# A change to a kernel

A Trainium2 kernel in Tile. Each change is traced through the code before it is run; then its result is given, and at the end why.

## The reference

~~~python
import jax, jax.numpy as jnp
from jax import lax
import numpy as np
D_MODEL = 2048
BATCH = 1
SEQ = 256
DEPTH = 1
GLA_HEADS = 4
GLA_DK = D_MODEL // (2 * GLA_HEADS)
GLA_DV = D_MODEL // GLA_HEADS
GLA_RANK = 16
GLA_TAU = 16.0
GLA_CHUNK = 64
FOX_HEADS = 8
FOX_DH = 128
FOX_BLOCK = 128
D_FF = 5632
CONV_W = 3
PLE_DIM = 256
LN_EPS = 1e-5
RMS_EPS = 1e-6
ALPHA = (2 * DEPTH) ** 0.25
BETA = (8 * DEPTH) ** -0.25
GLA_QK = GLA_HEADS * GLA_DK
GLA_V = GLA_HEADS * GLA_DV
FOX_W = FOX_HEADS * FOX_DH
SPLITS = (GLA_QK, GLA_QK, GLA_V, GLA_V, GLA_RANK,
          FOX_W, FOX_W, FOX_W, FOX_HEADS,
          D_MODEL, D_MODEL)
N_IN = sum(SPLITS)
kernel_name = "hybrid_gla_fox_gated_merge_deepnorm"
def layer_norm(x, g, b):
    xf = x.astype(jnp.float32)
    mu = jnp.mean(xf, -1, keepdims=True)
    var = jnp.mean(jnp.square(xf - mu), -1, keepdims=True)
    return ((xf - mu) * lax.rsqrt(var + LN_EPS) * g.astype(jnp.float32)
            + b.astype(jnp.float32)).astype(x.dtype)
def gla_chunked(q, k, v, log_a):
    B, S, H, DK = q.shape
    DV = v.shape[-1]
    n = S // GLA_CHUNK
    def to_chunks(t):
        return t.reshape(B, n, GLA_CHUNK, H, t.shape[-1]).transpose(1, 0, 3, 2, 4)
    qc, kc, vc, gc = (to_chunks(t) for t in (q, k, v, log_a))
    causal = jnp.tril(jnp.ones((GLA_CHUNK, GLA_CHUNK), bool))[:, :, None]
    def step(state, inp):
        qb, kb, vb, gb = inp
        bcum = jnp.cumsum(gb, axis=-2)
        inter = jnp.einsum('bhck,bhkv->bhcv', qb * jnp.exp(bcum), state)
        diff = bcum[..., :, None, :] - bcum[..., None, :, :]
        decay = jnp.exp(jnp.where(causal, diff, -jnp.inf))
        attn = jnp.einsum('bhtk,bhsk,bhtsk->bhts', qb, kb, decay)
        intra = jnp.einsum('bhts,bhsv->bhtv', attn, vb)
        blast = bcum[..., -1:, :]
        state = (jnp.exp(blast[..., 0, :])[..., None] * state
                 + jnp.einsum('bhsk,bhsv->bhkv', kb * jnp.exp(blast - bcum), vb))
        return state, inter + intra
    s0 = jnp.zeros((B, H, DK, DV), jnp.float32)
    _, o = lax.scan(step, s0, (qc, kc, vc, gc))
    return o.transpose(1, 0, 3, 2, 4).reshape(B, S, H, DV)
def fox_attention(q, k, v, log_f):
    B, S, H, Dh = q.shape
    nb = S // FOX_BLOCK
    c = jnp.cumsum(log_f, axis=1).transpose(0, 2, 1)
    qh = q.transpose(0, 2, 1, 3) * (Dh ** -0.5)
    kh = k.transpose(0, 2, 1, 3)
    vh = v.transpose(0, 2, 1, 3)
    qb = qh.reshape(B, H, nb, FOX_BLOCK, Dh).transpose(2, 0, 1, 3, 4)
    cb = c.reshape(B, H, nb, FOX_BLOCK).transpose(2, 0, 1, 3)
    pos_k = jnp.arange(S)
    def block(args):
        i, q_i, c_i = args
        pos_q = i * FOX_BLOCK + jnp.arange(FOX_BLOCK)
        s = (jnp.einsum('bhqd,bhkd->bhqk', q_i, kh)
             + c_i[..., :, None] - c[..., None, :])
        s = jnp.where(pos_k[None, :] <= pos_q[:, None], s, -jnp.inf)
        pr = jax.nn.softmax(s, axis=-1)
        return jnp.einsum('bhqk,bhkd->bhqd', pr, vh)
    o = lax.map(block, (jnp.arange(nb), qb, cb))
    return o.transpose(1, 0, 3, 2, 4).reshape(B, S, H, Dh)
def token_mixers(x, w_in, w_gla_lr, b_gla_lr, gla_norm_g, b_forget,
                 w_branch_gla, w_branch_fox, w_out):
    B, S, _ = x.shape
    f32 = jnp.float32
    proj = x @ w_in
    offsets = np.cumsum(SPLITS)[:-1].tolist()
    gq, gk, gv, gr, glr, fq, fk, fv, ff, ma, mb = jnp.split(proj, offsets, axis=-1)
    q = gq.reshape(B, S, GLA_HEADS, GLA_DK).astype(f32) * (GLA_DK ** -0.5)
    k = gk.reshape(B, S, GLA_HEADS, GLA_DK).astype(f32)
    v = gv.reshape(B, S, GLA_HEADS, GLA_DV).astype(f32)
    log_a = (jax.nn.log_sigmoid((glr @ w_gla_lr + b_gla_lr).astype(f32))
             / GLA_TAU).reshape(B, S, GLA_HEADS, GLA_DK)
    o = gla_chunked(q, k, v, log_a)
    o = o * lax.rsqrt(jnp.mean(o * o, -1, keepdims=True) + RMS_EPS) * gla_norm_g.astype(f32)
    o = (o.reshape(B, S, GLA_V) * jax.nn.silu(gr.astype(f32))).astype(x.dtype)
    y_gla = o @ w_branch_gla
    fqh = fq.reshape(B, S, FOX_HEADS, FOX_DH).astype(f32)
    fkh = fk.reshape(B, S, FOX_HEADS, FOX_DH).astype(f32)
    fvh = fv.reshape(B, S, FOX_HEADS, FOX_DH).astype(f32)
    log_f = jax.nn.log_sigmoid((ff + b_forget).astype(f32))
    of = fox_attention(fqh, fkh, fvh, log_f).reshape(B, S, FOX_W).astype(x.dtype)
    y_fox = of @ w_branch_fox
    merged = jax.nn.sigmoid(ma) * y_gla + jax.nn.sigmoid(mb) * y_fox
    return merged @ w_out
def causal_dwconv(h, w, b):
    S = h.shape[1]
    hp = jnp.pad(h, ((0, 0), (CONV_W - 1, 0), (0, 0)))
    y = b
    for j in range(CONV_W):
        y = y + hp[:, j:j + S, :] * w[j]
    return y
def conv_gated_mlp(x, w_gate, w_up, conv_w, conv_b, w_down):
    g = causal_dwconv(x @ w_gate, conv_w, conv_b)
    h = jax.nn.gelu(g) * (x @ w_up)
    return h @ w_down
def setup_inputs(seed: int = 0) -> dict:
    key = jax.random.key(seed)
    ks = jax.random.split(key, 24)
    f32 = jnp.float32
    def nrm(k, shape, scale):
        return jax.random.normal(k, shape, f32) * scale
    L = DEPTH
    return {
        "x": nrm(ks[0], (BATCH, SEQ, D_MODEL), 1.0),
        "p": nrm(ks[1], (DEPTH, BATCH, SEQ, PLE_DIM), 1.0),
        "w_in": nrm(ks[2], (L, D_MODEL, N_IN), D_MODEL ** -0.5),
        "w_gla_lr": nrm(ks[3], (L, GLA_RANK, GLA_QK), GLA_RANK ** -0.5),
        "b_gla_lr": nrm(ks[4], (L, GLA_QK), 0.1),
        "gla_norm_g": 1.0 + nrm(ks[5], (L, GLA_DV), 0.02),
        "b_forget": jax.random.uniform(ks[6], (L, FOX_HEADS), f32, 1.0, 5.0),
        "w_branch_gla": nrm(ks[7], (L, GLA_V, D_MODEL), GLA_V ** -0.5),
        "w_branch_fox": nrm(ks[8], (L, FOX_W, D_MODEL), FOX_W ** -0.5),
        "w_out": nrm(ks[9], (L, D_MODEL, D_MODEL), BETA * D_MODEL ** -0.5),
        "ln1_g": 1.0 + nrm(ks[10], (L, D_MODEL), 0.02),
        "ln1_b": nrm(ks[11], (L, D_MODEL), 0.02),
        "w_gate": nrm(ks[12], (L, D_MODEL, D_FF), D_MODEL ** -0.5),
        "w_up": nrm(ks[13], (L, D_MODEL, D_FF), D_MODEL ** -0.5),
        "conv_w": nrm(ks[14], (L, CONV_W, D_FF), CONV_W ** -0.5),
        "conv_b": nrm(ks[15], (L, D_FF), 0.02),
        "w_down": nrm(ks[16], (L, D_FF, D_MODEL), BETA * D_FF ** -0.5),
        "ln2_g": 1.0 + nrm(ks[17], (L, D_MODEL), 0.02),
        "ln2_b": nrm(ks[18], (L, D_MODEL), 0.02),
        "w_ple_gate": nrm(ks[19], (L, D_MODEL, D_MODEL), D_MODEL ** -0.5),
        "w_ple_proj": nrm(ks[20], (L, PLE_DIM, D_MODEL), BETA * PLE_DIM ** -0.5),
    }
def reference(x, p, w_in, w_gla_lr, b_gla_lr, gla_norm_g, b_forget,
              w_branch_gla, w_branch_fox, w_out, ln1_g, ln1_b,
              w_gate, w_up, conv_w, conv_b, w_down, ln2_g, ln2_b,
              w_ple_gate, w_ple_proj):
    for i in range(DEPTH):
        mix = token_mixers(x, w_in[i], w_gla_lr[i], b_gla_lr[i], gla_norm_g[i],
                           b_forget[i], w_branch_gla[i], w_branch_fox[i], w_out[i])
        x = layer_norm(ALPHA * x + mix, ln1_g[i], ln1_b[i])
        ffn = conv_gated_mlp(x, w_gate[i], w_up[i], conv_w[i], conv_b[i], w_down[i])
        x = layer_norm(ALPHA * x + ffn, ln2_g[i], ln2_b[i])
        x = x + jax.nn.sigmoid(x @ w_ple_gate[i]) * (p[i] @ w_ple_proj[i])
    return x
_drawn_inputs = setup_inputs
def setup_inputs(seed=0):
    import zlib
    import numpy as np
    out = dict(_drawn_inputs(seed))
    spreads = {}
    factors = {'w_gla_lr': 3.426,
     'b_gla_lr': 8.0,
     'gla_norm_g': 8.0,
     'ln1_g': 2.847,
     'ln1_b': 2.868,
     'conv_b': 8.0,
     'ln2_g': 2.95,
     'ln2_b': 2.962}
    for name, (base, spread) in spreads.items():
        noise = np.random.default_rng([zlib.crc32(name.encode()), seed]).standard_normal(out[name].shape)
        drawn = base * np.exp(spread * noise) if base else spread * noise
        out[name] = __import__('jax').numpy.asarray(drawn.astype(out[name].dtype))
    for name, factor in factors.items():
        out[name] = (out[name] * factor).astype(out[name].dtype)
    return out
~~~

## The kernel

This version passes the check below. Parts that the changes do not touch are left out, as marked.

~~~python
from contextlib import ExitStack
import numpy as np
import concourse.bass as bass
import concourse.tile as tile
from concourse import mybir
from concourse._compat import with_exitstack
F32 = mybir.dt.float32
F32R = mybir.dt.float32r
BF16 = mybir.dt.bfloat16
U8 = mybir.dt.uint8
AF = mybir.ActivationFunctionType
ALU = mybir.AluOpType
AX = mybir.AxisListType
PSUM = bass.MemoryType.PSUM
DRAM = bass.MemoryType.DRAM
P = 128
D = 2048
S = 256
DFF = 5632
NF = DFF // P
H = 4
DK = 256
FH = 8
TAU = 16.0
ALPHA = 2 ** 0.25
LN_EPS = 1e-5
RMS_EPS = 1e-6
NEG = -1.0e30
NS = 1048
GAPS = (96, 64, 80)
LO_SHIFT = 16
UA = (range(32, 136), range(224, 284))
P_STAT = 5000
P_LN1 = (4000, 2000)
P_LN2 = (4000, 1000)
PSM1 = 20
WO_ORDER = (tuple(range(8)), tuple(range(8)))
OUT_ORDER = ((0, 1, 3, 4, 5, 2, 6, 7), (0, 1, 3, 5, 2, 4, 6, 7))
GV_ORDER = ((0, 1, 2, 3, 4, 5, 7, 6),) * 2
GV_S = ((1, 2, 4, 5, 7),) * 2
GV_T = ((1, 2, 5, 7), (1, 2, 5, 7))
GR_T = ((1, 2, 5, 7), (1, 2, 5, 7))
GR_S = ((1, 2, 4, 5, 7),) * 2
X_S = (1, 2, 4, 5, 7)
WO_S = ((1, 2, 3, 4, 5), (1, 3, 5))
WO_C = (0, 6, 7)
DN_ORDER = (tuple(range(NF // 2)),
            tuple(range(NF // 2)))
DN_S = ((1, 3, 5, 6, 8, 9, 11, 12, 14, 15, 17, 18), (1, 3, 5, 6, 8, 9, 11, 12, 14, 15))
WO_T = ((1, 2, 3, 4, 5), (1, 3, 5))
DN_T = ((3, 6, 9, 12, 15, 18), (3, 6, 9, 12, 15))
PG_ORDER = (tuple(range(8)), tuple(range(8)))
PG_S = ((), (2, 3, 4))
PG_T = ((), (2, 3, 4))
AFF1 = ((0, 2, 3), (0, 2))
AFF2 = ((0, 2), (0, 2))
LN_ORDER = (1, 0, 3, 2)
GROWS = 96
OFF = dict(gq=0, gk=1024, gv=2048, gr=4096, glr=6144, fq=6160, fk=7184, fv=8208,
           ff=9232, ma=9240, mb=11288)
@with_exitstack
def tile_block(ctx: ExitStack, tc: tile.TileContext, wu, wfv, wpp, xT_in, x_in, pT_in, wlr,
               chan, gnorm, lng, ident_in, mask_in, cmask_in, out):
    nc = tc.nc
    cst = ctx.enter_context(tc.tile_pool(name="cst", bufs=1))
    ring = ctx.enter_context(tc.tile_pool(name="ring", bufs=5))
    def gap(n, cols):
        ctx.enter_context(tc.tile_pool(name=f"gap{n}", bufs=1)).tile([P, cols], F32, name=f"gap{n}")
    gap(0, GAPS[0])
    rhi = ctx.enter_context(tc.tile_pool(name="rhi", bufs=6))
    rlo = ctx.enter_context(tc.tile_pool(name="rlo", bufs=6))
    gap(1, GAPS[1])
    big = ctx.enter_context(tc.tile_pool(name="big", bufs=15))
    sm = ctx.enter_context(tc.tile_pool(name="sm", bufs=2))
    early = ctx.enter_context(ExitStack())
    ec = early.enter_context(tc.tile_pool(name="ec", bufs=1))
    gnb = ec.tile([P, 512], F32, name="gnb")
    first_ = ctx.enter_context(ExitStack())
    ec = first_.enter_context(tc.tile_pool(name="ec2", bufs=1))
    pmm = ctx.enter_context(tc.tile_pool(name="pmm", bufs=6, space=PSUM))
    pmx = ctx.enter_context(tc.tile_pool(name="pmx", bufs=2, space=PSUM))
    dr = ctx.enter_context(tc.tile_pool(name="dr", bufs=1, space=DRAM))
    def s8(shape, dt=F32, name=None):
        return big.tile(shape, dt, tag="S8", name=name)
    def t1(name):
        return sm.tile([P, 256], F32, tag="t1", bufs=6, name=name)
    def t2(name):
        return sm.tile([P, 512], F32, tag="t2", bufs=6, name=name)
    def mmtile(name):
        return pmm.tile([P, 512], F32, tag="mm", name=name)
    def mxtile(name):
        return pmx.tile([P, 512], F32, tag="mx", name=name)
    def copy(o, i, scale=1.0):
        return nc.scalar.activation(o, i, AF.Copy, bias=0.0, scale=scale)
    ctx.enter_context(tc.manual_schedule(engines={mybir.EngineType.SP}))
    nc.scalar.preload_act_table_set("natural_log_exp_and_others")
    warm = sm.tile([P, 512], BF16, tag="t1", bufs=6, name="warm")
# ... lines 98 to 102 left out
    NU = wu.shape[0]
    dn0 = NU - 16 - NF
    s_units = {b + nh * len(order[nh]) + i
               for b, order, sset in ((52, GV_ORDER, GV_S), (68, GV_ORDER, GR_S),
                                      (120, OUT_ORDER, WO_S), (dn0, DN_ORDER, DN_S),
                                      (NU - 16, PG_ORDER, PG_S))
               for nh in range(2) for i, n in enumerate(order[nh]) if n in sset[nh]}
    ready = {}
    parked = {b + nh * len(order[nh]) + order[nh].index(n): None
              for b, order, tset in ((52, GV_ORDER, GV_T), (68, GV_ORDER, GR_T), (120, OUT_ORDER, WO_T),
                                     (dn0, DN_ORDER, DN_T), (NU - 16, PG_ORDER, PG_T))
              for nh in range(2) for n in tset[nh]}
    parked = {u: i for i, u in enumerate(sorted(parked))}
    td = dr.tile([len(parked), P, 2048], F32, name="td")
    sd = dr.tile([len(DN_S[0]) // 2, P, 2048], F32, name="sd")
    hS = {}
    def lo_tile(u, name):
        o = 0 if any(u in r for r in UA) else LO_SHIFT
        return rlo.tile([P, 1152], F32R, tag="lo", name=f"lo{name}")[:, o:o + 1024]
    def differences(r0, r1, h, pinned=False):
        b12, b11, b22, b21 = r0[:, 0:512], r0[:, 512:1024], r1[:, 0:512], r1[:, 512:1024]
        sub = lambda o, a, b: nc.vector.tensor_tensor(o, a, b, ALU.subtract)
        if h == 0:
            i = sub(b11, b12, b11)
            if pinned:
                tc.keep_in_program_order(i)
            sub(b12, b12, b22)
        else:
            sub(b22, b22, b11)
            sub(b21, b21, b22)
    def park(w, i):
        for h in range(2):
            differences(w[:, 0:1024], w[:, 1024:2048], h, h == 0)
        nc.gpsimd.dma_start(td[i], w)
    def park_gen(units, lag, rest):
        for u in units:
            w = s8([P, 2048], name=f"td{parked[u]}")
            nc.sync.dma_start(w, wu[u])
            for _ in range(lag):
                yield
            park(w, parked[u])
            for _ in range(rest):
                yield
    def prep_s(u):
        r0, r1 = [ring.tile([P, 1024], F32, tag="raw", bufs=5, name=f"raw{u}_{h}")
                  for h in range(2)]
        b12, b11, b22, b21 = r0[:, 0:512], r0[:, 512:1024], r1[:, 0:512], r1[:, 512:1024]
        rt = (r0, r1)
        if u in parked:
            nc.sync.dma_start(b11, wu[u, :, 512:1024])
            nc.sync.dma_start(r1, wu[u, :, 1024:2048])
            w = s8([P, 2048], name=f"td{u}")
            nc.sync.dma_start(w, td[parked[u]])
            rt = (w[:, 0:1024], w[:, 1024:2048])
        else:
            for h, r in enumerate((r0, r1)):
                nc.sync.dma_start(r, wu[u, :, h * 1024:(h + 1) * 1024])
        if dn0 <= u < dn0 + NF:
            nh = (u - dn0) // (NF // 2)
            pair = DN_ORDER[nh][(u - dn0) % (NF // 2)]
            i = DN_S[0].index(pair)
            if i % 2 == 0:
                two = s8([P, 8, 256], F32R, name=f"hS{nh}_{pair}")
                nc.sync.dma_start(two.bitcast(F32), sd[i // 2].rearrange(
                    "p (i n) -> p i n", i=8))
                hS[nh, pair], hS[nh, DN_S[0][i + 1]] = two[:, 0:4], two[:, 4:8]
        def split(src, name, e=slice(0, 1024)):
            hi = rhi.tile([P, 1024], F32R, tag="hi", name=f"hi{u}_{name}")[:, e]
            lo = lo_tile(u, f"{u}_{name}")[:, e]
            copy(hi, src)
            nc.vector.tensor_tensor(lo, src, hi.bitcast(F32), ALU.subtract)
            return [(hi[:, o:o + 512], lo[:, o:o + 512]) for o in range(0, src.shape[1], 512)]
        x11, = split(b11, "b11", slice(512, 1024))
        x22, x21 = split(r1, "b2")
        if u not in parked:
            differences(r0, r1, 0)
        t3, t1_ = split(rt[0], "t13")
        if u not in parked:
            differences(r0, r1, 1)
        t2_, t4 = split(rt[1], "t24")
        ready[u] = [x11, x21, x22, t1_, t3, t2_, t4]
    def prep(pinned=False):
# ... lines 185 to 190 left out
        for h in range(2):
            raw = ring.tile([P, 1024], F32, tag="raw", bufs=5, name=f"raw{u}_{h}")
            nc.sync.dma_start(raw, wu[u, :, h * 1024:(h + 1) * 1024])
            hi = rhi.tile([P, 1024], F32R, tag="hi", name=f"hi{u}_{h}")
            copy(hi, raw)
            lo = lo_tile(u, f"{u}_{h}")
            i = nc.vector.tensor_tensor(lo, raw, hi.bitcast(F32), ALU.subtract)
            if pinned:
                tc.keep_in_program_order(i)
            his.append(hi)
            los.append(lo)
        ready[u] = (his, los)
    def unit(ahead=3):
        u = n_used[0]
        n_used[0] += 1
        while n_prep[0] < min(NU, u + ahead):
            prep()
        return ready.pop(u)
    xT = [s8([P, 4, 512], F32R, name=f"xT{g}") for g in range(4)]
    def load_x(g, k0, k1, step=2):
        for k in range(k0, k1, step):
            e = slice(k, k + step)
            raw = t2("xraw").rearrange("p (k t) -> p k t", t=S)[:, 0:step, :]
            nc.sync.dma_start(raw, xT_in[:, 4 * g + k:4 * g + k + step, :])
            copy(xT[g][:, e, 0:256], raw)
            nc.vector.tensor_tensor(xT[g][:, e, 256:512], raw,
                                    xT[g][:, e, 0:256].bitcast(F32), ALU.subtract)
    chn = cst.tile([P, chan.shape[1]], F32, name="chn")
# ... lines 219 to 222 left out
    ident = cst.tile([P, P], F32, name="ident")
    mask = ec.tile([P, 8, 256], U8, name="mask")
    cmask = ec.tile([P, 256], F32, name="cmask")
    reset = ec.tile([P, 256], F32, name="reset")
    ones = ec.tile([P, P], F32R, name="ones")
    gSt = ec.tile([P, 256], F32R, name="gSt")
    mhalf = cst.tile([P, 1], F32, name="mhalf")
# ... lines 230 to 233 left out
    def load_consts():
        nc.sync.dma_start(ident, ident_in)
        nc.sync.dma_start(chn, chan)
        nc.sync.dma_start(cmask, cmask_in)
    def load_consts2():
        nc.sync.dma_start(gnb, gnorm.broadcast_to([P, 512]))
        for i in range(2):
            maskf = ring.tile([P, 4, 256], F32, tag="raw", bufs=5, name=f"maskf{i}")
            nc.sync.dma_start(maskf, mask_in[:, 8 * i:8 * i + 8, :].rearrange(
                "p (l t) n -> p l (t n)", t=2))
            nc.gpsimd.tensor_copy(mask[:, 4 * i:4 * i + 4, :], maskf)
    def w_unit(ps, hi, lo, act, kts, first, last, hoff=0, tick=None):
        n = len(kts)
        for i, kt in enumerate(kts):
            a = act[kt // 4]
            w0 = (hoff + i) * P
            nc.tensor.matmul(ps, lhsT=hi[i // 8 if hoff == 0 else 0][:, w0 % 1024:w0 % 1024 + P],
                             rhs=a[:, kt % 4, :], start=first and i == 0, stop=False)
            nc.tensor.matmul(ps[:, 256:512],
                             lhsT=lo[i // 8 if hoff == 0 else 0][:, w0 % 1024:w0 % 1024 + P],
                             rhs=a[:, kt % 4, 0:256], start=False, stop=last and i == n - 1)
            if tick is not None:
                tick(i)
    def w_phase(ps, hi, lo, act, t, kts, part=slice(None)):
        p4 = ps.rearrange("p (s t n) -> p s t n", s=2, t=2)
        for kt in kts[part]:
            a = act[kt // 4][:, kt % 4, :]
            w = slice(kt % 8 * P, kt % 8 * P + P)
            nc.tensor.matmul(p4[:, :, t, :], lhsT=hi[kt // 8][:, w],
                             rhs=a.rearrange("p (s t n) -> p s t n", s=2, t=2)[:, :, t, :],
                             start=t == 0 and kt == kts[0], stop=False)
            if t == 1:
                nc.tensor.matmul(ps[:, 256:512], lhsT=lo[kt // 8][:, w], rhs=a[:, 0:256],
                                 start=False, stop=kt == kts[-1])
    def comb(ps, o, scale=1.0):
        tmp = t1("tmp")
        copy(tmp, ps[:, 256:512], scale)
        a = ps[:, 0:256]
        if len(o.shape) == 3:
            a, tmp = [v.rearrange("p (t n) -> p t n", t=2) for v in (a, tmp)]
        if scale == 1.0:
            nc.vector.tensor_tensor(o, a, tmp, ALU.add)
        else:
            nc.vector.scalar_tensor_tensor(o, a, scale, tmp, ALU.mult, ALU.add)
# ... lines 278 to 291 left out
    def pull(n, gens=mixers):
        for _ in range(n):
            while gens:
                try:
                    next(gens[0])
                    break
                except StopIteration:
                    gens.pop(0)
# ... lines 300 to 304 left out
        def mm(i, w, toks, cs=(0, 1), part=None):
            for j in range(2):
                kt = 2 * i + j
                x_mm(banks, (w[0][j], w[1][j]), act[kt // 4][:, kt % 4, :], toks,
                     kt == 0, kt == K - 1, cs, part)
# ... lines 310 to 315 left out
        def tail_mm(t, c, i):
            mm(n - tail + i, us[i], (t,), (c,))
            if i == tail - 1:
                evac(t, c, banks[t][c][0])
# ... lines 320 to 332 left out
    def log_sigmoid(z, o, m, n):
        az = t2("az")
        nc.scalar.activation(az[:m, :n], z, AF.Abs, bias=0.0, scale=1.0)
        nc.scalar.activation(az[:m, :n], az[:m, :n], AF.Exp, bias=0.0, scale=-1.0)
        nc.scalar.activation(az[:m, :n], az[:m, :n], AF.Ln, bias=1.0, scale=1.0)
        nc.vector.scalar_tensor_tensor(o, z, 0.0, az[:m, :n], ALU.min, ALU.subtract)
# ... lines 339 to 341 left out
    def fv_prep(u, hs=(0, 1), his=None, los=None, between=None):
        his, los = his or [], los or []
        for h in hs:
            raw = ring.tile([P, NS], F32, tag="raw", bufs=5, name=f"fvraw{u}_{h}")
# ... lines 346 to 358 left out
    held = [ring.tile([P, NS], F32, tag="raw", bufs=5, name=f"held{i}") for i in range(3)]
    for r in held:
        nc.gpsimd.memset(r[:, 0:1], 0.0)
    def release(i, lo):
        nc.gpsimd.tensor_copy(held[i][:, 0:1], lo[:, 0:1].bitcast(F32))
# ... lines 364 to 424 left out
    cd = dr.tile([FH, 256], F32, name="cd")
# ... lines 426 to 434 left out
    zl = sm.tile([FH, 1], F32, tag="zl", bufs=1, name="zl")
# ... lines 436 to 441 left out
    ct = sm.tile([P, 2 * FH], F32, tag="ct", bufs=1, name="ct")
    zc_ = ec.tile([FH, 256], F32, name="zc")
    nc.vector.tensor_copy(zc_, zf[:, :256])
    def fox_columns():
        pct = mxtile("pct")
        for t in range(2):
            nc.tensor.transpose(pct[:, 8 * t:8 * t + FH], zc_[:, t * P:t * P + P],
                                ident[:FH, :FH])
        copy(ct, pct[:, 0:2 * FH])
    gb = s8([P, H, 512], name="gb")
    gt = sm.tile([P, H, 2, 1], F32, tag="gt", bufs=1, name="gt")
# ... lines 453 to 475 left out
    def gates_gen():
        for h in range(H):
            gla_gates(h)
            yield
        fox_columns()
    mixers.append(gates_gen())
    ofT = [s8([P, 4, 512], F32R, name=f"ofT{i}") for i in range(2)]
    def fox_gen():
        lgs, sts, ptss = {}, {}, {}
        halves = ((256, 128), (0, 256))
        def logits(h):
# ... lines 487 to 497 left out
            st = sts[h] = sm.tile([P, 8], F32, tag="fst", name="fst")
            nc.vector.tensor_reduce(st[:, 0:1], lg[:, 256:384], AX.X, ALU.max, negate=True)
            nc.vector.tensor_reduce(st[:, 1:2], lg[:, 0:256], AX.X, ALU.max, negate=True)
        def softmax(h):
            lg, st = lgs[h], sts.pop(h)
            for t, (o, n) in enumerate(halves):
                nc.scalar.activation(lg[:, o:o + n], lg[:, o:o + n], AF.Exp,
                                     bias=st[:, t:t + 1], scale=1.0,
                                     accum_out=st[:, 2 + t:3 + t])
            nc.vector.reciprocal(st[:, 4:6], st[:, 2:4])
            for t, (o, n) in enumerate(halves):
                nc.vector.tensor_scalar(lg[:, o:o + n], lg[:, o:o + n], st[:, 4 + t:5 + t],
                                        None, ALU.mult)
        def turn(h):
            lg = lgs.pop(h)
            pt = mxtile(f"pt{h}")
            for i, d in enumerate((1, 2, 0)):
                nc.tensor.transpose(pt[:, d * P:d * P + P], lg[:, i * P:i * P + P], ident)
            pts = ptss[h] = t2("pts")[:, 0:384]
            copy(pts, pt[:, 0:384])
        def values(h):
            pts = ptss.pop(h)
            po = mmtile(f"po{h}")
            nc.tensor.matmul(po[:, 0:256], lhsT=fv[:, 0, h * P:h * P + P], rhs=pts[:, 0:256],
                             start=True, stop=False)
            nc.tensor.matmul(po[:, 128:256], lhsT=fv[:, 1, h * P:h * P + P],
                             rhs=pts[:, 256:384], start=False, stop=True)
            dst = ofT[h // 4][:, h % 4, :]
            copy(dst[:, 0:256], po[:, 0:256])
            nc.vector.tensor_tensor(dst[:, 256:512], po[:, 0:256],
                                    dst[:, 0:256].bitcast(F32), ALU.subtract)
# ... lines 529 to 537 left out
    stored = [u for u in parked if 52 <= u < 84]
    parks = [park_gen(stored[:4], 2, 1)]
# ... lines 540 to 556 left out
    def a_gen():
        nc.gpsimd.memset(at_all, 0.0)
        def diag(h):
            q, k = gq[:, h, :], gk[:, h, :]
            pr = t2("pr")
            nc.vector.tensor_tensor(pr, q, k, ALU.mult)
            pr4 = pr.rearrange("p (t c n) -> p t c n", t=2, c=2)
            ps = t1("prs").rearrange("p (t n) -> p t n", t=2)
            nc.vector.tensor_tensor(ps, pr4[:, :, 0, :], pr4[:, :, 1, :], ALU.add)
            phl = sm.tile([P, 2, 2, P], F32R, tag="t2", bufs=6, name="phl")
            copy(phl[:, 0], ps)
            nc.vector.tensor_tensor(phl[:, 1], ps, phl[:, 0].bitcast(F32), ALU.subtract)
            return phl
        def diag_put(h, phl):
            pa = mxtile(f"pa{h}")
            for i in range(2):
                nc.tensor.matmul(pa[:, 0:256], lhsT=ones, rhs=phl[:, i], start=i == 0,
                                 stop=i == 1)
            nc.vector.copy_predicated(at[h][:, 0:256], mask[:, 0, :], pa[:, 0:256])
        def level(h, lev):
            q, k, b = gq[:, h, :], gk[:, h, :], gb[:, h, :]
            L = 1 << lev
# ... lines 579 to 606 left out
        def level_put(h, lev):
            A = at[h]
# ... lines 609 to 638 left out
    parks = [park_gen(stored[4:8], 2, 0), park_gen(stored[8:], 2, 0)]
# ... lines 640 to 655 left out
    ofd = dr.tile([2, P, 2048], F32, name="ofd")
    for i in range(2):
        nc.gpsimd.dma_start(ofd[i], ofT[i].rearrange("p k t -> p (k t)").bitcast(F32))
    def cell(o, i):
        return o[:, i, 0:P], o[:, i, P:256]
    def s_sums(y):
        a11, a21, a12, a22 = [y[:, k, t * P:t * P + P] for k in range(2) for t in range(2)]
        v = t2("sums").rearrange("p (i t) -> p i t", t=P)
        for i, a, b, op in ((0, a21, a22, ALU.add), (2, a21, a11, ALU.subtract),
                            (1, v[:, 0], a11, ALU.subtract), (3, a12, v[:, 1], ALU.subtract)):
            nc.vector.tensor_tensor(v[:, i], a, b, op)
        return v
# ... lines 668 to 682 left out
    def s_half(nm, nh, order, sset, cl, st, zof, ev, tail=0, mid={}, end=None, ahead=3,
               residual=True, fine=None):
        if nh == 0:
            C = [[mmtile(f"{nm}0_{t}{c}") for c in range(2)] for t in range(2)]
            p1, p5 = [mmtile(f"{nm}0_p{i}") for i in (1, 5)]
            p6 = p7 = None
        else:
            C = [[f(f"{nm}1_{t}{c}") for c in range(2)] for t, f in enumerate((mxtile, mmtile))]
# ... lines 691 to 697 left out
        done = {}
        def mm(ps, x, w, e=slice(0, 512)):
            k = done[id(ps)] = done.get(id(ps), 0) + 1
            nc.tensor.matmul(ps[:, e], lhsT=x, rhs=w, start=k == 1,
                             stop=k == total.get(id(ps), 3 * ns))
        def classic(pair, w, toks=(0, 1), cs=(0, 1)):
            for j in range(2):
                for t in toks:
                    ah, al = cl(pair, j, t)
                    for x, v in ((ah, w[0][j]), (ah, w[1][j]), (al, w[0][j])):
                        for c in cs:
                            mm(C[t][c], x, v[:, c * 512:c * 512 + 512])
        def strassen(pair, ops):
            nonlocal p6, p7
            if p6 is None:
                p6, p7 = [mxtile(f"{nm}0_p{i}") for i in (6, 7)]
            prods = (p1, C[0][0], C[0][1], p5, p7, p6, C[1][0])
            for ps, i, (hi, lo) in zip(prods, left, ops):
                ah, al = st(pair, i)
                for x, v in ((ah, hi), (ah, lo), (al, hi)):
                    mm(ps, x, v)
# ... lines 719 to 747 left out
        def tail_mm(t, c, i):
            classic(order[n - tail + i], us[i], (t,), (c,))
            if i == tail - 1:
                ev(t, c, C[t][c])
# ... lines 752 to 776 left out
    def x_sums(pairs):
        for i, pair in pairs:
# ... lines 779 to 782 left out
            elif i == 3:
                w = ec.tile([P, 2, 512], F32R, tag="vh", name="xS3")
                ws = [w.rearrange("p j (i n) -> p (j i) n", i=2)]
            else:
                ws = [sm.tile([P, 2, 256], F32R, tag="t2", bufs=6, name=f"xS{i}{j}")
                      for j in range(2 if i == 2 else 1)]
                if i == 4:
                    w = ec.tile([P, 512], F32R, tag="vl", name="xS4")
                    ws.append(w.rearrange("p (i n) -> p i n", i=2))
            m = 4 // len(ws)
            xS[pair] = [ws[j // m][:, j % m, :] for j in range(4)]
            y = t2("xy").rearrange("p (k t) -> p k t", t=S)
            nc.sync.dma_start(y, xT_in[:, 2 * pair:2 * pair + 2, :])
            v = s_sums(y)
            for j, w in enumerate(ws):
# ... lines 798 to 802 left out
    def x_cl(pair, j, t):
        kt = 2 * pair + j
        a = xT[kt // 4][:, kt % 4, :]
        return a[:, t * P:t * P + P], a[:, 256 + t * P:256 + t * P + P]
    def x_st(pair, i):
        if i < 3:
            return x_cl(pair, (0, 1, 1)[i], (0, 0, 1)[i])
        o = xS[pair][i - 3]
        return o[:, 0:P], o[:, P:256]
    def q_unit(ps, act, k, first, last, tick=None):
        hi, lo = unit()
        def part(i, t):
            kt = 4 * k + i
            o = act[kt // 4][:, kt % 4, :]
            ah, al = o[:, t * P:t * P + P], o[:, 256 + t * P:256 + t * P + P]
            h, l = [w[i // 2][:, i % 2 * 512:i % 2 * 512 + 512] for w in (hi, lo)]
            for j, (x, v) in enumerate(((ah, h), (ah, l), (al, h))):
                nc.tensor.matmul(ps[t], lhsT=x, rhs=v, start=first and i == 0 and j == 0,
                                 stop=last and i == 3 and j == 2)
# ... lines 822 to 829 left out
    def merge_gate(n, tick=None):
        q, k = n // 4, n % 4
        if k == 0:
            psm[q] = [mmtile(f"psm{q}{t}") for t in range(2)]
        q_unit(psm[q], xT, k, k == 0, k == 3, tick)
        if k < 3:
            return
        if q % 2 == 0:
            sg[q // 2] = s8([P, 2, 1024], name=f"sg{q // 2}")
        for t, ps in enumerate(psm.pop(q)):
            nc.scalar.activation(sg[q // 2][:, t, q % 2 * 512:q % 2 * 512 + 512], ps, AF.Tanh,
                                 bias=0.0, scale=0.5)
    for n in range(PSM1):
        pull(1, parks)
        if n == PSM1 - 6:
            mixers.append(x_sums(list(enumerate(X_S))[:3]))
        merge_gate(n, lambda i: pull(1, levels) if (4 * n + i) * 25 // (4 * PSM1)
                   != (4 * n + i + 1) * 25 // (4 * PSM1) else None)
        pull(1)
# ... lines 849 to 853 left out
    ec = early.enter_context(tc.tile_pool(name="ec3", bufs=1))
    mixers.append(x_sums(list(enumerate(X_S))[3:]))
    while mixers:
        pull(1)
    vg = [s8([P, 2, 2, 512], name=f"vg{h}") for h in range(H)]
    for nh in range(2):
        def ev_v(t, c, ps, nh=nh):
            z = vg[2 * nh + c][:, 0, t, :]
            with tc.high_priority(P_STAT):
                nc.vector.tensor_tensor(z, z, ps, ALU.add)
        s_half("gv", nh, GV_ORDER[nh], GV_S[nh], x_cl, x_st, lambda t, g: vg[g][:, 0, t, :], ev_v,
               residual=False)
    def gate(z, src):
        th = t2("th")
        nc.scalar.activation(th, src, AF.Tanh, bias=0.0, scale=0.5)
        nc.vector.scalar_tensor_tensor(th, th, 1.0, src, ALU.add, ALU.mult)
        nc.vector.scalar_tensor_tensor(z, th, 0.5, gnb, ALU.mult, ALU.mult)
    for nh in range(2):
        def ev_r(t, c, ps, nh=nh):
            z = vg[2 * nh + c][:, 1, t, :]
            with tc.high_priority(P_STAT):
                nc.vector.tensor_tensor(z, z, ps, ALU.add)
            if 2 * nh + c == 0:
                gate(z, z)
        s_half("gr", nh, GV_ORDER[nh], GR_S[nh], x_cl, x_st, lambda t, g: vg[g][:, 1, t, :], ev_r,
               residual=False)
    oT = [None] * H
    def o_gen():
        parts, ogs = {}, {}
        def split(h):
            vh = ec.tile([P, 2, 512], F32R, tag="vh", name=f"vh{h}")
            copy(vh, vg[h][:, 0])
            vl = [ec.tile([P, 512], F32R, tag="vl", name=f"vl{h}"),
                  sm.tile([P, 512], F32R, tag="t2", bufs=6, name="vl1")]
# ... lines 888 to 891 left out
            ah, al = [sm.tile([P, 384], F32R, tag="t2", bufs=6, name=n) for n in ("ath", "atl")]
# ... lines 893 to 895 left out
        def product(h):
            vs, ah, al = parts.pop(h)
            for t in range(2):
# ... lines 899 to 905 left out
                st = sm.tile([P, 2], F32, tag="gst", name="gst")
# ... lines 907 to 914 left out
        def turn(h):
            oT[h] = s8([P, 4, 512], F32R, name=f"oT{h}")
            for t in range(2):
                og = ogs.pop((h, t))
                pt = mxtile(f"gt{h}_{t}")
                for i in range(4):
                    nc.tensor.transpose(pt[:, i * P:i * P + P], og[:, i * P:i * P + P], ident)
                split_T(pt, oT[h], t)
        def gates(h):
            for t in range(2):
                gate(vg[h][:, 1, t, :], vg[h][:, 1, t, :])
# ... lines 926 to 928 left out
                if r == 0 and 0 <= h < H and (h or f is not gates):
                    f(h)
            yield
    def split_T(pt, dst, t):
        p3 = pt.rearrange("p (k t) -> p k t", t=P)
        hi = dst[:, :, t * P:t * P + P]
        copy(hi, p3)
        nc.vector.tensor_tensor(dst[:, :, 256 + t * P:256 + t * P + P], p3,
                                hi.bitcast(F32), ALU.subtract)
    mixers.append(o_gen())
    for n in range(PSM1, 32):
        if n in (26, 28):
            i = n // 2 - 13
            ofT[i] = s8([P, 4, 512], F32R, name=f"ofTr{i}")
            nc.sync.dma_start(ofT[i].rearrange("p k t -> p (k t)").bitcast(F32), ofd[i])
        merge_gate(n, lambda i: pull(1) if i % 2 == 0 and 2 * n + i // 2 > 2 * PSM1 + 2 else None)
    while mixers:
        pull(1)
    early.close()
    late = ctx.enter_context(tc.tile_pool(name="late", bufs=1))
    mC, mS = {}, {}
    parks = [park_gen([u for u in parked if 120 <= u < 136], 2, 1)]
    def turn_pair(pair):
        z = sg[pair // 4]
        o = pair % 4 * 256
        pt = mxtile(f"mt{pair}")
        for k in range(2):
            for t in range(2):
                nc.tensor.transpose(pt[:, (2 * k + t) * P:(2 * k + t + 1) * P],
                                    z[:, t, o + k * P:o + k * P + P], ident)
        p3 = pt.rearrange("p (k t) -> p k t", t=S)
        if pair not in WO_C:
            yp = t2("yp")
            copy(yp, pt)
            mS[pair] = sums(yp.rearrange("p (k t) -> p k t", t=S), f"mS{pair}", 0.5,
                            pair not in WO_S[1])
            return
        i = WO_C.index(pair)
        if i % 2 == 0:
            mC[i // 2] = s8([P, 4, 512], F32R, name=f"mC{i // 2}")
        dst = mC[i // 2][:, i % 2 * 2:i % 2 * 2 + 2, :]
        copy(dst[:, :, 0:256], p3, 0.5)
        nc.vector.scalar_tensor_tensor(dst[:, :, 256:512], p3, 0.5,
                                       dst[:, :, 0:256].bitcast(F32), ALU.mult, ALU.subtract)
    for q in range(4):
# ... lines 974 to 976 left out
        for k in range(4):
            q_unit(psa, oT, k, k == 0, k == 3)
            pull(1, parks)
            if q and k in (1, 2):
                turn_pair(2 * q - 3 + k)
# ... lines 982 to 984 left out
        for k in range(2):
            q_unit(psb, ofT, k, k == 0, k == 1)
            pull(1, parks)
        for t in range(2):
            nc.vector.scalar_tensor_tensor(zb[t], zb[t], 1.0, psb[t], ALU.add, ALU.mult)
            nc.vector.tensor_tensor(za[t], za[t], zb[t], ALU.add)
    x1d = dr.tile([2, P, 2048], F32, name="x1d")
    ppd = dr.tile([2, P, 1024], F32, name="ppd")
    def ln_steps(zof, stats, t, act_out, gb_, cg, cb, nm, prio, aff):
        mv = sm.tile([P, 8], F32, tag="mv", name="mv")
        started = []
        def stat():
            with tc.high_priority(P_STAT):
                nc.vector.bn_aggr(mv[:, 0:2], stats[t])
                nc.vector.tensor_scalar(mv[:, 2:3], mv[:, 1:2], LN_EPS, None, ALU.add)
                nc.gpsimd.tensor_tensor(mv[:, 3:4], mv[:, 2:3], mhalf, ALU.pow)
                nc.vector.tensor_scalar(mv[:, 4:5], mv[:, 0:1], -1.0, mv[:, 3:4],
                                        ALU.mult, ALU.mult)
        def norm(g):
            e = slice(g * 512, g * 512 + 512)
            zc = zof(t, g)
            with tc.high_priority(prio):
                if g in aff:
                    i = nc.vector.scalar_tensor_tensor(zc, zc, mv[:, 0:1], gb_[0][:, e],
                                                       ALU.subtract, ALU.mult)
                    if started and nm == "l2":
                        tc.keep_in_program_order(i)
                    started.append(g)
                    nc.vector.scalar_tensor_tensor(zc, zc, mv[:, 3:4], gb_[1][:, e],
                                                   ALU.mult, ALU.add)
# ... lines 1015 to 1038 left out
        return stat, norm, turn
    def out_proj(nh, tail, mid, end=None):
        def cl(pair, j, t):
            if pair not in WO_C:
                return cell(mS[pair], ((0, 7), (1, 2))[j][t])
            i = WO_C.index(pair)
            a = mC[i // 2][:, i % 2 * 2 + j, :]
            return a[:, t * P:t * P + P], a[:, 256 + t * P:256 + t * P + P]
        def ev(t, c, ps):
            zc = z1of(t, 2 * nh + c)
            with tc.high_priority(P_STAT):
                nc.vector.tensor_tensor(zc, zc, ps, ALU.add)
                if tail:
                    nc.vector.bn_stats(st1[t][:, 2 * nh + c, :], zc)
        s_half("wo", nh, OUT_ORDER[nh], WO_S[nh], cl, lambda pair, i: cell(mS[pair], i), z1of, ev,
               tail, mid, end)
    def affine(zof, gb_, after, done):
        for t in range(2):
            for g in [g for g in range(4) if g not in done[t]]:
                zc = zof(t, g)
                for b, op in zip(gb_, (ALU.mult, ALU.add)):
                    tc.keep_in_program_order(nc.vector.tensor_tensor(
                        zc, zc, b[:, g * 512:g * 512 + 512], op))
                    yield
            after(t)
    def load_gain(li, i):
        g = s8([P, 2048], name=f"lnb{li}{i}")
        nc.sync.dma_start(g, lng[2 * li + i].broadcast_to([P, 2048]))
        gain[li].append(g)
    def ple_prep(half):
        w = [s8([P, 2048], F32R, name=f"pw{half}{i}") for i in range(2)]
        pt_ = s8([P, 2, 512], F32R, name=f"pTs{half}")
        pTs = [pt_[:, k, :] for k in range(2)]
        for k in range(2):
            raw = ring.tile([P, 1024], F32, tag="raw", bufs=5, name=f"praw{half}{k}")
            nc.sync.dma_start(raw, wpp[half, :, k * 1024:k * 1024 + 1024])
            o = slice(k * 1024, k * 1024 + 1024)
            copy(w[0][:, o], raw)
            nc.vector.tensor_tensor(w[1][:, o], raw, w[0][:, o].bitcast(F32), ALU.subtract)
        pT = t2("pTr").rearrange("p (k t) -> p k t", t=S)
        nc.sync.dma_start(pT, pT_in)
        for k in range(2):
            copy(pTs[k][:, 0:256], pT[:, k, :])
            nc.vector.tensor_tensor(pTs[k][:, 256:512], pT[:, k, :],
                                    pTs[k][:, 0:256].bitcast(F32), ALU.subtract)
        return w, pTs
    def ple_proj(half, w, pTs):
        banks = [[[mmtile(f"pp{half}{t}{c}")] for c in range(2)] for t in range(2)]
        for k in range(2):
            o = slice(k * 1024, k * 1024 + 1024)
            x_mm(banks, (w[0][:, o], w[1][:, o]), pTs[k], (0, 1), k == 0, k == 1)
        return banks
    z1 = [s8([P, 2048], name=f"z1{t}") for t in range(2)]
    st1 = [sm.tile([P, 4, 6], F32, tag=f"st1{t}", bufs=1, name=f"st1{t}") for t in range(2)]
    gain = [[], []]
    def z1of(t, g):
        return z1[t][:, g * 512:g * 512 + 512]
    def load_z1():
        for t in range(2):
            nc.sync.dma_start(z1[t], x_in[t])
    def stats1():
        for t in range(2):
            for g in range(2):
                nc.vector.bn_stats(st1[t][:, g, :], z1of(t, g))
    x1T = []
    pq, first = [], []
    def end1(tail_mm):
        x1T.extend(s8([P, 4, 512], F32R, name=f"x1T{g}") for g in range(4))
        with tc.manual_schedule(engines={mybir.EngineType.PE}):
            pb = [[[mmtile(f"pp0{t}{c}")] for c in range(2)] for t in range(2)]
            ps, us = [], []
            def proj(k, t):
                o = slice(k * 1024, k * 1024 + 1024)
                w, pTs = pq[0]
                x_mm(pb, (w[0][:, o], w[1][:, o]), pTs[k], (t,), k == 0, k == 1)
            def put(t):
                for c in range(2):
                    o = t2("ppo")
                    tc.keep_in_program_order(copy(o, pb[t][c][0]))
                    nc.gpsimd.dma_start(ppd[t, :, c * 512:c * 512 + 512], o)
            kts = [4 * g + i for g in LN_ORDER for i in range(4)]
            def phase0(i, part):
                if i == len(us):
                    us.append(unit())
                    ps.append(mmtile(("psg0", "psu0", "psg1")[i]))
                w_phase(ps[i], *us[i], x1T, 0, kts, part)
            def phase1(j):
                for i in range(3):
                    w_phase(ps[i], *us[i], x1T, 1, kts, slice(4 * j, 4 * j + 4))
            for c in range(2):
                for i in range(2):
                    tail_mm(0, c, i)
            G = LN_ORDER
# ... lines 1132 to 1151 left out
            put(0)
            for g in G[:2]:
                norm1(g)
            proj(1, 1)
            for i in range(3):
                phase0(i, slice(0, 12))
                turn1(G[i])
                if i == 0:
                    put(1)
                    for g in G[2:]:
                        norm1(g)
            for i in range(3):
                phase0(i, slice(12, 16))
            for j in range(4):
                phase1(j)
                if j == 1:
                    turn1(G[3])
            first.extend(ps)
    def begin_out():
        for pair in (6, 7):
            turn_pair(pair)
        load_z1()
    out_proj(0, 0, {0: begin_out, 2: lambda: pq.append(ple_prep(0)),
                    5: lambda: load_gain(0, 0)})
    out_proj(1, 2, {3: lambda: load_gain(0, 1), 4: stats1}, end1)
    mixers.append(affine(z1of, gain[0], lambda t: nc.gpsimd.dma_start(x1d[t], z1[t]), AFF1))
    tc.keep_in_program_order(nc.scalar.preload_act_table_set("gelu_apprx_tanh_and_others"))
    late.tile([P, GAPS[2]], F32, name="gap2")
    hC = {}
    parks = [park_gen([u for u in parked if u >= dn0], 1, 1)]
    def gate_up(name):
        if first:
            return first.pop(0)
        hi, lo = unit()
        ps = mmtile(name)
        w_unit(ps, hi, lo, x1T, range(16), True, True)
        return ps
    for n in range(NF):
        psg = gate_up(f"psg{n}")
        g = t2(f"gp{n}")
        nc.gpsimd.memset(g[:, 0:2], 0.0)
        comb(psg, g[:, 2:258])
        cw = [chn[:, c_cw + j * NF + n:c_cw + j * NF + n + 1] for j in range(3)]
        for i in range(2):
            nc.gpsimd.tensor_copy(g[:, 258 + i:259 + i], g[:, 129 - i:130 - i])
# ... lines 1197 to 1220 left out
        if pair in DN_S[0] and j == 1:
            v = s_sums(yp)
            for i in range(2):
                w = sm.tile([P, 2, 256], F32R, tag="t2", bufs=6, name="hs")
# ... lines 1225 to 1233 left out
        if n >= 4:
            pull(1, parks)
    z2 = [None, None]
    st2 = [sm.tile([P, 4, 6], F32, tag=f"st2{t}", bufs=1, name=f"st2{t}") for t in range(2)]
    x2T = []
    def z2of(t, g):
        return z2[g // 2][:, t, g % 2 * 512:g % 2 * 512 + 512]
    def load_z2(nh):
        z2[nh] = s8([P, 2, 1024], name=f"z2{nh}")
        for t in range(2):
            nc.sync.dma_start(z2[nh][:, t, :], x1d[t, :, nh * 1024:nh * 1024 + 1024])
    pb, pq = [], []
    def bn(t, g):
        nc.vector.bn_stats(st2[t][:, g, :], z2of(t, g))
    def down(nh, tail, mid):
        def cl(pair, j, t):
            a = hC[pair // 2][:, pair % 2 * 2 + j, :]
            return a[:, t * P:t * P + P], a[:, 256 + t * P:256 + t * P + P]
        def st(pair, i):
            if i < 3:
                return cl(pair, (0, 1, 1)[i], (0, 0, 1)[i])
            return cell(hS[nh, pair], i - 3)
        def ev(t, c, ps):
            g = 2 * nh + c
            with tc.high_priority(P_STAT if tail else 0):
                nc.vector.tensor_tensor(z2of(t, g), z2of(t, g), ps, ALU.add)
                if tail:
                    bn(t, g)
# ... lines 1262 to 1264 left out
    def end2(tail_mm):
        x2T.extend(s8([P, 4, 512], F32R, name=f"x2T{g}") for g in range(4))
        w, pTs = pq[0]
        with tc.manual_schedule(engines={mybir.EngineType.PE}):
            for c in range(2):
# ... lines 1270 to 1289 left out
            for k, t in ((0, 0), (1, 0), (0, 1), (1, 1)):
                o = slice(k * 1024, k * 1024 + 1024)
                x_mm(pb, (w[0][:, o], w[1][:, o]), pTs[k], (t,), k == 0, k == 1)
                if (k, t) == (0, 0):
# ... lines 1294 to 1297 left out
    def begin2(mm):
# ... lines 1299 to 1311 left out
        return 4
    down(0, 0, {8: lambda: load_z2(0)})
    def late_loads():
        for t in range(2):
            for g in range(2):
                bn(t, g)
        load_gain(1, 0)
    down(1, 2, {4: lambda: load_z2(1), 7: late_loads, 10: lambda: load_gain(1, 1), 14: lambda: pq.append(ple_prep(1))})
    pp = [s8([P, 2, 1024], name=f"ppk{i}") for i in range(2)]
    for t in range(2):
        for c in range(2):
            copy(pp[1][:, t, c * 512:c * 512 + 512], pb[t][c][0])
    mixers.append(affine(z2of, gain[1], lambda t: None, AFF2))
    def mid3():
        for t in range(2):
            nc.sync.dma_start(pp[0][:, t, :], ppd[t])
    def put(z, nh, t, c, ab=(0, 512)):
        th = t2("tho")
        r = t2("res")
        e = slice(*ab)
        w = slice(c * 512 + ab[0], c * 512 + ab[1])
        o = slice(nh * 1024 + w.start, nh * 1024 + w.stop)
        nc.scalar.activation(th[:, e], z, AF.Tanh, bias=0.0, scale=0.5)
        nc.vector.scalar_tensor_tensor(th[:, e], th[:, e], 1.0, pp[nh][:, t, w],
                                       ALU.add, ALU.mult)
        nc.vector.scalar_tensor_tensor(r[:, e], th[:, e], 0.5, z2[nh][:, t, w],
                                       ALU.mult, ALU.add)
        (nc.gpsimd if nh == 0 else nc.sync).dma_start(out[t, :, o], r[:, e])
    def g_cl(pair, j, t):
        kt = 2 * pair + j
        a = x2T[kt // 4][:, kt % 4, :]
        return a[:, t * P:t * P + P], a[:, 256 + t * P:256 + t * P + P]
    gS_ = {}
    def g_sums(pairs):
        two = s8([P, 8, 256], F32R, name=f"gS{pairs[0]}")
        for i, pair in enumerate(pairs):
            o = two[:, 4 * i:4 * i + 4]
            a = x2T[pair // 2][:, pair % 2 * 2:pair % 2 * 2 + 2, :].bitcast(F32)
            y = t2("gy").rearrange("p (k t) -> p k t", t=S)
            nc.vector.tensor_tensor(y, a[:, :, 0:256], a[:, :, 256:512], ALU.add)
            v = s_sums(y)
            copy(o[:, :, 0:P], v)
            nc.vector.tensor_tensor(o[:, :, P:256], v, o[:, :, 0:P].bitcast(F32), ALU.subtract)
            gS_[pair] = o
    def g_st(pair, i):
        if i < 3:
            return g_cl(pair, (0, 1, 1)[i], (0, 0, 1)[i])
        return cell(gS_[pair], i - 3)
    zg = s8([P, 2, 2, 512], name="zg")
    def ev_g(t, c, ps, halves=None):
        z = zg[:, t, c, :]
        if halves is None:
            nc.vector.tensor_tensor(z, z, ps, ALU.add)
            put(z, 1, t, c)
            return
        for b, h in enumerate(halves):
            e = slice(256 * b, 256 * b + 256)
            if b == 0:
                with tc.high_priority(P_STAT):
                    nc.vector.tensor_tensor(z[:, e], z[:, e], h, ALU.add)
            put(h if b else z[:, e], 1, t, c, (e.start, e.stop))
    def pre_g(ps):
        z = zg[:, 1, 1, :]
        with tc.high_priority(P_STAT):
            nc.vector.tensor_tensor(z, z, ps, ALU.add)
    def mid4():
        mid3()
        g_sums(PG_S[1][:2])
    x_half("pg0", x2T, 16, lambda t, c, ps: put(ps, 0, t, c), pulls=2,
           begin=begin2, mid=(mid4, 4))
    s_half("pg", 1, PG_ORDER[1], PG_S[1], g_cl, g_st, lambda t, g: zg[:, t, g - 2, :], ev_g,
           3, {0: lambda: g_sums(PG_S[1][2:])}, residual=False, fine=pre_g)
    assert n_used[0] == NU, (n_used[0], NU)
def _wst(w):
    k, n = w.shape
    kt, nt = k // P, n // P
    per = 2048 // (kt * P)
    a = w.reshape(kt, P, nt // per, per, P).transpose(2, 1, 3, 0, 4)
    return a.reshape(nt // per, P, 2048)
def _xst(w):
    k, n = w.shape
    a = w.reshape(k // 256, 2, P, n // 1024, 1024).transpose(3, 0, 2, 1, 4)
    return a.reshape((k // 256) * (n // 1024), P, 2048)
def _qst(w):
    k, n = w.shape
    a = w.reshape(k // 512, 4, P, n // 512, 512).transpose(3, 0, 2, 1, 4)
    return a.reshape(-1, P, 2048)
def _sst(w, orders, ssets):
    out = []
    for nh, (order, sset) in enumerate(zip(orders, ssets)):
        for n in order:
            b = [[w[(2 * n + j) * P:(2 * n + j + 1) * P,
                    nh * 1024 + c * 512:nh * 1024 + c * 512 + 512] for c in range(2)]
                 for j in range(2)]
            out.append(np.concatenate([b[0][1], b[0][0], b[1][1], b[1][0]] if n in sset
                                      else b[0] + b[1], 1))
    return np.stack(out)
def _fold(a):
    return np.concatenate([a[:P], a[P:][::-1]], 0)
def _chan(v):
    return v.reshape(-1, P).T
def _layout(i):
# ... lines 1414 to 1439 left out
    for lev in range(1, 8):
        L = 1 << lev
# ... lines 1442 to 1449 left out
def kernel(**inputs):
# ... lines 1451 to 1456 left out
    for name, a in host.items():
        a = np.ascontiguousarray(a)
        arrays[f"in_{name}_dram"] = a
        args.append(nc.dram_tensor(f"in_{name}_dram", a.shape, mybir.dt.from_np(a.dtype),
                                   kind="ExternalInput").ap())
    o = nc.dram_tensor("out_0_dram", (2, P, D), F32, kind="ExternalOutput").ap()
# ... lines 1463 to 1467 left out
~~~

## The check

Each version is built for the chip and then run in the instruction-level simulator with its race detector on. The run must end, and the outputs must be finite and agree with the reference within bounds. A version can fail by a data race, a semaphore race, a deadlock, NaN or inf, wrong values, a read of memory that it has not written, or a refusal by the build. The simulator fills memory that was never written with NaN and refuses most reads of bytes that still belong to an earlier tile. Tile gives a tile its slot at its first write; tiles of one tag take their slots in the order in which the code first writes them, while other ready work may be reordered; a deadlock over slots is found when the kernel is built. The race detector takes semaphore waits and drains, with what follows from them, as order. Queue order serves between TensorE's matmuls and transposes, except in the row-tile case below; on another engine it does not order a compute instruction's write after an earlier compute instruction's read, whatever the distance. It also counts as data races, when nothing orders them, two engines on one PSUM bank and 32-partition quadrant, reads included; two matmuls from different row tiles of one tiling mode into one bank and quadrant; and two Pool instructions in which different Q7 cores both read or both write the same 16 partitions, the cores being counted from each operand's start partition. A wait on an engine's compute instruction covers its earlier compute instructions. Most reads of SBUF or PSUM bytes last written under another tensor's name are refused, padding included.

## Change 1, to the kernel above

~~~diff
--- before.py
+++ after.py
@@ -42,12 +42,12 @@
 GR_T = ((1, 2, 5, 7), (1, 2, 5, 7))
 GR_S = ((1, 2, 4, 5, 7),) * 2
 X_S = (1, 2, 4, 5, 7)
-WO_S = ((1, 2, 3, 4, 5), (1, 3, 5))
-WO_C = (0, 6, 7)
+WO_S = ((1, 2, 3, 4, 5, 6), (1, 3, 5))
+WO_C = (0, 7)
 DN_ORDER = (tuple(range(NF // 2)),
             tuple(range(NF // 2)))
 DN_S = ((1, 3, 5, 6, 8, 9, 11, 12, 14, 15, 17, 18), (1, 3, 5, 6, 8, 9, 11, 12, 14, 15))
-WO_T = ((1, 2, 3, 4, 5), (1, 3, 5))
+WO_T = ((1, 2, 3, 4, 5, 6), (1, 3, 5))
 DN_T = ((3, 6, 9, 12, 15, 18), (3, 6, 9, 12, 15))
 PG_ORDER = (tuple(range(8)), tuple(range(8)))
 PG_S = ((), (2, 3, 4))
@@ -1093,9 +1093,10 @@
     gain = [[], []]
     def z1of(t, g):
         return z1[t][:, g * 512:g * 512 + 512]
-    def load_z1():
+    def load_z1(nh):
+        e = slice(nh * 1024, nh * 1024 + 1024)
         for t in range(2):
-            nc.sync.dma_start(z1[t], x_in[t])
+            nc.sync.dma_start(z1[t][:, e], x_in[t, :, e])
     def stats1():
         for t in range(2):
             for g in range(2):
@@ -1170,9 +1171,11 @@
     def begin_out():
         for pair in (6, 7):
             turn_pair(pair)
-        load_z1()
-    out_proj(0, 0, {0: begin_out, 2: lambda: pq.append(ple_prep(0)),
-                    5: lambda: load_gain(0, 0)})
+    def load_first():
+        load_z1(0)
+        pq.append(ple_prep(0))
+    out_proj(0, 0, {0: begin_out, 2: load_first, 5: lambda: load_z1(1),
+                    7: lambda: load_gain(0, 0)})
     out_proj(1, 2, {3: lambda: load_gain(0, 1), 4: stats1}, end1)
     mixers.append(affine(z1of, gain[0], lambda t: nc.gpsimd.dma_start(x1d[t], z1[t]), AFF1))
     tc.keep_in_program_order(nc.scalar.preload_act_table_set("gelu_apprx_tanh_and_others"))
~~~

### Trace

1. The hunks, in order.
 - `WO_S[0]` gains 6 and `WO_C` becomes `(0, 7)`. Touched: `s_units`, the host layout in `_sst`, the branch in `turn_pair`, `mS`, `mC`, and in `out_proj` both `cl` and the `WO_S[nh]` passed to `s_half`.
 - `WO_T[0]` gains 6. Touched: `parked`, the first dimension of `td`, the unit list of the third park generator, and one more S8 load in `prep_s`.
 - `load_z1` takes `nh` and loads 1024 columns of each `z1[t]`, from `x_in[t, :, e]`.
 - `begin_out` no longer loads z1. `load_first` runs at mid 2, `load_z1(1)` at mid 5, and `load_gain(0, 0)` moves from mid 5 to mid 7.

2. Do device and host agree on the layout of the new unit? `OUT_ORDER[0]` is (0, 1, 3, 4, 5, 2, 6, 7), so pair 6 has index 6 and its unit is 120 + 6 = 126. `_sst` writes `b[0][1], b[0][0], b[1][1], b[1][0]` for a pair in the set, and `s_units` is built from the same `WO_S`. `kernel` is partly left out, but both sides take one constant. The layout closes.

3. Is pair 6 served in both halves? `turn_pair(6)` finds `pair not in WO_C`, copies `pt` to `yp` and sets `mS[6]` by `sums(..., 0.5, pair not in WO_S[1])`. The flag is true, as it already was for pairs 2 and 4. In the second half pair 6 is classic, and `cl` reads `cell(mS[pair], ((0, 7), (1, 2))[j][t])`. The body of `sums` is left out; pairs 2 and 4 take the identical arguments.

4. `mC` with `WO_C = (0, 7)`: pair 0 has i = 0 and allocates `mC0`; pair 7 has i = 1 and writes `mC[0][:, 2:4, :]`. `cl` reads `mC[i // 2][:, i % 2 * 2 + j, :]`, rows 0–1 for pair 0 and 2–3 for pair 7. `turn_pair(7)` in `begin_out` is the writer of the second part. No `mC1` is needed any more. This closes.

5. Are the z1 bytes loaded before use? `load_z1(0)` covers columns 0–1023, which `z1of(t, 0)` and `z1of(t, 1)` name and which `ev` of nh = 0 adds to. `load_z1(1)` at mid 5 covers groups 2 and 3, used in nh = 1. `stats1` reads groups 0 and 1 during nh = 1. Both `e` slices together make 2048 columns. Whether `s_half` touches `zof` before mid 2 lies in left-out lines, so that part stays unsettled. The operands are ordinary SP loads between DRAM and SBUF.

6. The parked units need their differences in `td` before `prep_s` loads them. `parked` over 120–135 was: first half pairs 1, 2, 3, 4, 5 at indices 1, 5, 2, 3, 4, so units 121–125; second half with `OUT_ORDER[1]` = (0, 1, 3, 5, ...), pairs 1, 3, 5 at 1, 2, 3, so units 129, 130, 131. That is eight units. With the change unit 126 comes in: 121–126, 129, 130, 131, which is nine. `parked` is rebuilt by `enumerate(sorted(parked))`, so the generator sees them in that order and 131 is last.

7. How many generator steps does one unit take? In `park_gen(..., 2, 1)` a unit loads `w`, yields twice (`lag` = 2), calls `park(w, parked[u])`, and yields once (`rest` = 1). Hence three calls to `next` per unit: load at call 3i + 1, second yield at 3i + 2, `park` during 3i + 3.
 - Unit 121 (i = 0): load at call 1, park at call 3.
 - Unit 125 (i = 4): load at 13, park at 15.
 - Unit 130 (i = 7): load at 22, park at 24.
 - Unit 131 (i = 8): load at 25, park at 27.

8. How many calls are made? The loop `for q in range(4)` has four `pull(1, parks)` in `for k in range(4)` and two in `for k in range(2)`: 4 × 6 = 24. The old list of eight needed exactly 24, so the eighth `park` fell in the last pull. The new ninth unit would begin at call 25.

9. Is there a later drain? After the loop come `x1d`, `ppd`, definitions, and the two `out_proj` calls. The callbacks `begin_out`, `load_first`, `load_z1`, `load_gain`, `ple_prep` and `stats1` contain no pull on `parks`. Then `parks = [park_gen([u for u in parked if u >= dn0], 1, 1)]` replaces the list and drops the unfinished generator. The left-out lines in the q loop, `s_half`, `prep` and `end1` could hold another pull; no printed line has one.

10. What does unit 131 do then? `unit()` reaches it in nh = 1 at index 3, pair 5, a member of `WO_S[1]`. `prep_s(131)` sees `u in parked`, loads only `b11` and `r1` from `wu`, and issues `nc.sync.dma_start(w, td[parked[u]])`. The sole writer of that slice is `nc.gpsimd.dma_start(td[i], w)` in `park`, which never ran for 131. Other slices of `td` were written, but this [128, 2048] slice holds no written byte. The values would go on through `split(rt[0], "t13")` and `split(rt[1], "t24")` into products of the second out projection.

11. Remaining place: S8 use. Unit 126 adds two transient S8 tiles, the park generator's `w` and `td126`, while `mC1` gives way to `mS6` and z1's first write moves to mid 2, after pair 6 and 7 are turned. Both z1 tiles get their slots in `load_z1(0)`, and `ple_prep(0)` follows in the same callback, so the earlier z1-then-pw order is kept. A full slot count cannot be formed because `sums` and `s_half` are partly left out. No printed line shows a cycle.

12. Weighing: the layout, `mS`, `mC` and z1 edits hold in the printed lines. The park count does not: nine units at three calls need 27 calls for the last store and 24 are printed. The read of `td[parked[131]]` then finds memory never written, on every schedule, before NaN could spread into the output. Only a hidden pull would save it. The forecast is a failure by a read of unwritten memory.

Verdict before the run: it reads memory that it has not written, or goes out of bounds (chance of passing: 9 in 100).

### Result

The version produced NaN or inf.

~~~text
NonfiniteError: td_110 has 262144 nan elements, 100%
~~~

## Trying a fix

Steps 7 to 10 found it: 262144 is 128 × 2048, one slice of `td`, likely unit 131's, whose store needed call 27 of 24. The ninth unit in `WO_T` set it off. A repair must fit nine stores; dropping the idle call does so, keeping the load-to-store lag.

~~~diff
--- before.py
+++ after.py
@@ -948,5 +948,5 @@
     late = ctx.enter_context(tc.tile_pool(name="late", bufs=1))
     mC, mS = {}, {}
-    parks = [park_gen([u for u in parked if 120 <= u < 136], 2, 1)]
+    parks = [park_gen([u for u in parked if 120 <= u < 136], 2, 0)]
     def turn_pair(pair):
         z = sg[pair // 4]
~~~

With `rest` = 0, unit i loads at call 2i + 1 and stores during call 2i + 3, so unit 131 is stored at call 19 of 24 and later pulls find an empty list. The next load now follows each store at once and may wait for an S8 slot, as in the earlier generators with (2, 0). The remaining risk is slot pressure, or a fault in the moved z1 loads that left-out lines hide. Chance of passing: 83 in 100.

The patched version passed the check.

The patched version passed (it was not run on a chip), so all nine units are stored in time; the pass also clears the split z1 loads that the forecast feared. It cures the fault and keeps the whole change. It gives up the spare call between units: the stores end at call 19 and five pulls idle. A drain of `parks` after the q loop, `while parks: pull(1, parks)`, would be another place; it is untried.

## Why change 1 failed

A slice of `td` has to be stored before `prep_s` loads it. The rule comes from the code and the check, which fills unwritten memory with NaN. Before the change, eight units at three calls each used up the 24 printed pulls exactly, so the last store fell in the last pull, with no margin. A chip would be harmed too (not run): leftover DRAM contents would enter the products.

The trace in hindsight. The forecast reached the cause. Steps 7 and 8 decided it by counting calls against pulls, and steps 9 and 10 followed the dropped generator to the load.

Step 1 has one slip that changes nothing: the generator for the units from 120 is the fourth printed `park_gen`, in the third printed `parks` list. The verdict's class also differs from the reported one: the forecast named a read of unwritten memory, and the check reported its NaN fill.

The failure settles step 9's doubt: no hidden pull saved the last store. Steps 3, 5 and 11 rested on left-out lines of `sums` and `s_half`. The patched version keeps the new layout and the split z1 loads and passes, so those doubts did not come true. The runs showed no second fault.

To carry over. When a change alters the list, the calls per item or the pulls of a generator that a fixed number of pulls advances, count the calls needed against the pulls made, and check that each item's store comes before its load, and the last one before the generator is replaced.
